# A change to a kernel

A Trainium2 kernel in Tile. Each change is traced through the code before it is run; then its result is given, and at the end why.

## The inputs

From the reference program:

~~~python
D_MODEL = 1024
BATCH = 1
SEQ = 1024
DEPTH = 1
CTX_LEN = 256
GRID_W = 64
N_MOD = 6
D_FF = 4 * D_MODEL
CHUNK = 64
NORM_EPS = 1e-6
HY_C = D_MODEL // 4
HY_ORDER = 2
HY_SHORT = 3
HY_EMB = 33
HY_FH = 64
HY_DECAY_TARGET = 1e-2
HY_FAST_PCT = 0.3
HY_SLOW_PCT = 1.5
GLA_H = 4
GLA_VW = 3 * D_MODEL // 8
GLA_KW = GLA_VW // 2
GLA_DK = GLA_KW // GLA_H
GLA_DV = GLA_VW // GLA_H
GLA_RANK = 16
GLA_TAU = 16.0
GDN_H = 4
GDN_W = 3 * D_MODEL // 8
GDN_D = GDN_W // GDN_H
GDN_SHORT = 7
D_MIX = HY_C + GLA_VW + GDN_W
HY_IN = 3 * HY_C
GLA_IN = 2 * GLA_KW + 2 * GLA_VW + 2 * GLA_RANK
GDN_IN = 4 * GDN_W + 4 * GDN_H
IN_SIZES = (HY_IN, GLA_IN, GDN_IN)
N_IN = HY_IN + GLA_IN + GDN_IN
F32 = jnp.float32
DEPTH_2 = 2
ATT_HEADS = 8
ATT_KV_HEADS = 2
ATT_HEAD_DIM = 64
ATT_WIDTH = ATT_HEADS * ATT_HEAD_DIM
KV_WIDTH = ATT_KV_HEADS * ATT_HEAD_DIM
WINDOW = 128
BLOCK = 128
ROPE_BASE = 10000.0
M_HEADS = 4
M_HEAD_DIM = 128
M_WIDTH = M_HEADS * M_HEAD_DIM
CONV_K = 5
CHUNK_2 = 128
N_DIR = 2
def setup_inputs(seed=0):
    out = dict(first_inputs(seed))
    for name, value in second_inputs(seed + 1).items():
        if name != "x":
            out[name + "_2"] = value
    return out
def setup_inputs(seed=0):
    import zlib
    import numpy as np
    out = dict(_drawn_inputs(seed))
    spreads = {}
    factors = {'hy_conv_b': 2.907,
     'hy_sin_freq': 2.827,
     'gla_b_a': 8.0,
     'gla_norm_g': 4.985,
     'gdn_norm_g': 4.729,
     'b_ada_2': 6.131,
     'norm_g_2': 8.0,
     'conv_b_2': 64.0,
     'sink_2': 8.0,
     'head_g_2': 8.0,
     'final_g_2': 8.17}
    for name, (base, spread) in spreads.items():
        noise = np.random.default_rng([zlib.crc32(name.encode()), seed]).standard_normal(out[name].shape)
        drawn = base * np.exp(spread * noise) if base else spread * noise
        out[name] = __import__('jax').numpy.asarray(drawn.astype(out[name].dtype))
    for name, factor in factors.items():
        out[name] = (out[name] * factor).astype(out[name].dtype)
    return out
~~~

## The kernel

This version passes the check below. Parts that the changes do not touch are left out, as marked.

~~~python
import math
from contextlib import ExitStack, contextmanager
from itertools import chain
import numpy as np
import concourse.bass as bass
import concourse.tile as tile
from concourse import mybir
F32 = mybir.dt.float32
F32R = mybir.dt.float32r
BF16 = mybir.dt.bfloat16
U32 = mybir.dt.uint32
AF = mybir.ActivationFunctionType
# ... lines 13 to 16 left out
D = 1024
T = 1024
CT = 256
TT = T + CT
KT = 8
# ... lines 22 to 82 left out
    for nm, ok in (("sF", j < i), ("sB", j > i)):
# ... lines 84 to 121 left out
def rope_tables():
# ... lines 123 to 125 left out
    inv = (np.float32(10000.0) ** (-np.arange(0, 32, 2, dtype=np.float32) / np.float32(32))).astype(np.float32)
# ... lines 127 to 135 left out
class Builder:
    def __init__(self, tc, A, offs, es):
        self.tc, self.nc, self.A, self.es = tc, tc.nc, A, es
# ... lines 139 to 141 left out
        self.cst = es.enter_context(tc.tile_pool(name="cst", bufs=1, reuse_waits="tile"))
        self.wp = es.enter_context(tc.tile_pool(name="wp", bufs=2, reuse_waits="tile"))
        self.dr = es.enter_context(tc.tile_pool(name="dr", bufs=1, space=DRAM))
# ... lines 145 to 178 left out
    def pool(self, es, name, bufs=1, side=None, psum=False):
        kw = dict(space=PSUM) if psum else {}
        return es.enter_context(self.tc.tile_pool(name=self.nm(name), bufs=bufs, side=side, reuse_waits="tile", **kw))
    def tiler(self, pool):
        return lambda tag, bufs, shape, dt=F32: pool.tile(list(shape), dt, name=self.nm(tag), tag=tag, bufs=bufs)
    def nm(self, s):
        self.uid += 1
        return f"{s}_{self.uid}"
    def const(self, name, shape, dt=F32):
        return self.cst.tile(shape, dt, name=name, tag=name)
    def dram(self, name, shape, dt=F32):
        return self.dr.tile(shape, dt, name=name, tag=name)
    def small(self, shape, tag, bufs=2, dt=F32):
        return self.sm.tile(shape, dt, name=self.nm(tag), tag=tag, bufs=bufs)
    @contextmanager
    def smalls(self, side=None, pool=None):
        with ExitStack() as es:
            old = getattr(self, "sm", None)
            self.sm = pool or self.pool(es, "sm", 2, side)
            yield
            self.sm = old
    @contextmanager
    def psums(self, side=None, **tags):
        with ExitStack() as es:
            old = dict(getattr(self, "pools", {}))
            self.pools = dict(old, **{t: self.pool(es, "ps" + t, n, side, True) for t, n in tags.items()})
            yield
            self.pools = old
    def ps(self, tag="px"):
        return self.pools[tag].tile([128, 512], F32, name=self.nm(tag), tag=tag)
    def mm(self, out, a, b, start=True, stop=True):
        self.nc.tensor.matmul(out, a, b, start=start, stop=stop)
# ... lines 211 to 223 left out
        (eng or self.nc.vector).tensor_scalar(out=out, in0=in0, scalar1=s1, scalar2=s2, op0=op0, **kw)
    def gcopy(self, out, in_):
        self.ts(out, in_, 1.0, ALU.mult, 0.0, ALU.add, eng=self.nc.gpsimd)
# ... lines 227 to 239 left out
    def silu(self, out, x, tmp, eng=None):
        self.sigm(tmp, x)
        (eng or self.nc.vector).tensor_mul(out=out, in0=x, in1=tmp)
# ... lines 243 to 249 left out
    def w_raw(self, i):
        tag = ("wr", "wh", "wl")[i % 3]
        return self.wp.tile([128, 1024], F32, name=self.nm("wm"), tag=tag, bufs=self.WBUFS[tag])
# ... lines 253 to 256 left out
    WBUFS = {"wr": 2, "wh": 2, "wl": 2}
    def w_split(self, raw, src=None, leng=None):
        hi, lo = (self.wp.tile(list(raw.shape), F32R, name=self.nm(t), tag=t, bufs=self.WBUFS[t]) for t in ("wh", "wl"))
        self.split(raw, hi, lo, leng=leng or self.wleng)
        return hi, lo
    def w_tile(self, shape):
        return self.wp.tile(list(shape), F32, name=self.nm("wr"), tag="wr", bufs=self.WBUFS["wr"])
    def mod_cols(self, w, b, sv, dst, tile, hook):
        nc, nv = self.nc, sv.shape[2]
        acc = [self.small([128, 1024], f"ma{v}", 1) for v in range(nv)]
        p = self.ps()
        for k in range(KT):
            for h in range(2):
                raw = tile(2 * k + h)
                nc.sync.dma_start(out=raw, in_=w[k * 128 : (k + 1) * 128, h * 1024 : h * 1024 + 1024])
                if h == 0:
                    for j in range(8):
                        c0 = (k * 8 + j) * nv
                        self.mm(p[:, c0 : c0 + nv], raw[:, j * 128 : (j + 1) * 128], sv[:, k, :])
                    continue
                cv = lambda v: sv[:, k, v : v + 1]
                if k == 0:
                    self.ts(acc[0], raw, cv(0), ALU.mult)
                else:
                    self.stt(acc[0], raw, cv(0), acc[0], ALU.mult, ALU.add)
                if nv > 1 and k == 0:
                    self.act(acc[1], raw, AF.Copy, scale=cv(1))
                elif nv > 1:
                    self.act(raw, raw, AF.Copy, scale=cv(1))
                    nc.gpsimd.tensor_add(out=acc[1], in0=acc[1], in1=raw)
            hook(k)
        p2 = self.ps()
        pv = p[:, : KT * 8 * nv].rearrange("p (k j v) -> p v j k", v=nv, k=KT)
        for v in range(nv):
            nc.vector.reduce_sum(dst[:, v, 0:8], pv[:, v], axis=AX.X)
            for j in range(8):
                self.mm(p2[:, v * 8 + j : v * 8 + j + 1], acc[v][:, j * 128 : (j + 1) * 128], self.ones[:, 0:1])
        nc.vector.tensor_copy(out=dst[:, :, 8:16], in_=p2[:, : nv * 8].rearrange("p (v j) -> p v j", v=nv))
        nc.vector.tensor_add(out=dst, in0=dst, in1=b.unsqueeze(1).broadcast_to([128, nv, 16]))
    def shift_scale(self, m, v, g, gs):
        self.stt(gs, m[:, v, 8:16], 1.0, g, ALU.add, ALU.mult)
# ... lines 298 to 303 stand in the diff
            nc.sync.dma_start(out=raw, in_=w[k * 128 : (k + 1) * 128, :])
            for v in range(nv):
                cv = cvs[v][:, k : k + 1]
                if v == 0 and eng == "dve":
                    if k == 0:
                        self.ts(acc[0], raw, cv, ALU.mult)
                    else:
                        self.stt(acc[0], raw, cv, acc[0], ALU.mult, ALU.add)
                elif k == 0:
                    self.act(acc[v], raw, AF.Copy, scale=cv)
                else:
                    self.act(raw, raw, AF.Copy, scale=cv)
                    nc.gpsimd.tensor_add(out=acc[v], in0=acc[v], in1=raw)
            yield
        p = self.ps()
        for v in range(nv):
            for j in range(8):
                self.mm(p[:, v * 8 + j : v * 8 + j + 1], acc[v][:, j * 128 : (j + 1) * 128], self.ones[:, 0:1])
        for v in range(nv):
            nc.vector.tensor_add(out=outs[v], in0=p[:, v * 8 : v * 8 + 8], in1=b)
        yield
    def col_row(self, name, col):
# ... lines 326 to 329 left out
        row = self.dram(name, [1, D])
# ... lines 331 to 336 left out
    def norm_T(self, tl, x_dram, n_tiles, gs, sh, xT, col0, bufs=5, group=4):
        for g0 in range(0, n_tiles, group):
            xs = []
            for t in range(g0, min(g0 + group, n_tiles)):
                x = tl("nx", bufs, (128, D))
                self.nc.sync.dma_start(out=x, in_=x_dram[t * 128 : (t + 1) * 128, :])
                self.rms_scale(tl, x)
                xs.append(x)
            self.norm_cols(tl, xs, gs, sh, xT, col0 + g0 * 128)
    def rms_scale(self, tl, x, g=None):
        ss, rs, tm = (self.small([128, 1], n, 3) for n in ("nss", "nrs", "ntm"))
        self.act(tl(*self.JUNK, (128, D), BF16), x, AF.Square, accum_out=ss)
        self.ts(ss, ss, 1.0 / D, ALU.mult, EPS, ALU.add)
# ... lines 350 to 354 left out
    def norm_cols(self, tl, xs, gs, sh, xT, c0, heng="dve"):
        n = len(xs) * 128
        for k in range(KT):
            p = self.ps()
            for i, xn in enumerate(xs):
# ... lines 360 to 363 left out
    def w_unit(self, w, m, leng=None):
        raw = self.w_tile([128, KT, m])
        self.nc.sync.dma_start(out=raw, in_=w.rearrange("(k p) n -> p k n", p=128))
        return self.w_split(raw, leng=leng)
    def proj(self, w, m, xT, segs, evac):
        hi, lo = self.w_unit(w, m)
        for c0, n in segs:
            p = self.ps("pm")
            for k in range(KT):
                self.mm3(p[:m, :n], (hi[:, k, :], lo[:, k, :]), self.cols(xT[k], c0, n), k == 0, k == KT - 1)
# ... lines 374 to 384 left out
    def conv(self, acc, u, taps, segs, bias=None):
        K = taps.shape[1]
        h = K // 2
        lo, hi = segs[0][0], segs[-1][0] + segs[-1][1] * segs[-1][2]
        if bias is None:
# ... lines 390 to 392 left out
        for s0, cnt, ln in segs:
            av = acc[:, s0 : s0 + cnt * ln].rearrange("p (r n) -> p r n", n=ln)
            uv = u[:, s0 : s0 + cnt * ln].rearrange("p (r n) -> p r n", n=ln)
            for j in range(K):
                o = j - h
                if o:
# ... lines 399 to 405 stand in the diff
        V, G = self.nc.vector, self.nc.gpsimd
        q = math.sqrt(0.5)
        a = self.hy_quarters(x)
        e = [EO[:, i].rearrange("p r c -> p (r c)") for i in range(8)]
        b0, b1 = tb
        V.tensor_add(out=b0, in0=a[0], in1=a[2])
        V.tensor_add(out=b1, in0=a[1], in1=a[3])
        V.tensor_add(out=e[0], in0=b0, in1=b1)
        G.tensor_sub(out=e[3], in0=a[3], in1=a[1])
        V.tensor_sub(out=e[1], in0=b0, in1=b1)
        G.tensor_sub(out=e[2], in0=a[0], in1=a[2])
# ... lines 417 to 424 left out
        V = self.nc.vector
# ... lines 426 to 442 left out
        V.tensor_add(out=Ya[:, 0], in0=Er, in1=P[:, 0])
        V.tensor_add(out=Ya[:, 1], in0=Ei, in1=P[:, 1])
        V.tensor_sub(out=Yb[:, 0], in0=Er, in1=P[:, 0])
        V.tensor_sub(out=Yb[:, 1], in0=P[:, 1], in1=Ei)
# ... lines 447 to 463 left out
    def hy_hidden(self, tl):
        nc, A, V = self.nc, self.A, self.nc.vector
        h, w3c = tl("h", 1, (128, 512)), tl("w3c", 1, (128, 2, 2, 256))
        with self.smalls(), ExitStack() as es:
            t1 = self.tiler(self.pool(es, "hyf1"))
# ... lines 469 to 478 left out
            for li, dst in ((0, a0), (1, h)):
# ... lines 480 to 485 left out
                self.act(dst, p, AF.Identity, scale=freq[:, li : li + 1], bias=fb[:, li : li + 1])
                self.sin(dst, n)
                if li == 0:
                    yield
            w3v = w3.rearrange("p (o d c) -> p o d c", o=2, d=2)
            V.tensor_add(out=w3c[:, :, 0], in0=w3v[:, :, 0], in1=w3v[:, :, 1])
            V.tensor_sub(out=w3c[:, :, 1], in0=w3v[:, :, 0], in1=w3v[:, :, 1])
# ... lines 493 to 503 stand in the diff
            flat = lambda t: t.rearrange("p r c -> p (r c)")
            for o in range(2):
                for j in range(2):
                    seq = tl("sq", 1, (128, 8, 256))
                    for t in range(0, 8, 2):
# ... lines 509 to 524 left out
                    for k in (0, 4, 2, 1, 3):
# ... lines 526 to 544 left out
                        for k1, Y in self.hy_pair(k, Ep, None if k in (0, 4) else Ip, yt, lambda: tl("P", 1, (128, 2, 256))):
                            p = self.ps()[:, 0:256]
                            C, S, Sn = self.hy_table(tl, k1, 0)
                            one = k1 in (0, 8)
                            self.mm(p, Sn if j else C, Y[:, 0], True, one)
                            if not one:
                                self.mm(p, C if j else S, Y[:, 1], False, True)
# ... lines 552 to 557 stand in the diff
        EO = tl("EO", 1, (128, 8, 2, 256))
        self.hy_fwd4(x, EO, [tl("Y", 3, (128, 512)) for _ in range(2)])
        G.tensor_mul(out=x, in0=x, in1=self.r["hy_d"][:, o * 256 : o * 256 + 256].unsqueeze(1).broadcast_to([128, 8, 256]))
        seq, rest, pend = [], [(0, 2), (1, 2), (2, 2), (3, 2), (4, 1)], []
        def front():
            if not pend:
                k, n = rest.pop(0)
# ... lines 565 to 571 stand in the diff
            if k == 0:
                self.mm(pv[:, 0], C, Y[:, 0], True, True)
                self.mm(pv[:, 1], Sn, Y[:, 0], True, True)
            else:
                self.mm(pv, C, Y, True, False)
                self.mm(pv[:, 0], S, Y[:, 1], False, False)
                self.mm(pv[:, 1], Sn, Y[:, 0], False, True)
            seq.append(dict(k=k, k1=k1, f=f, pv=pv))
        def mid(c):
            t1, t2, pv, f = tl("t1", 3, H), tl("t2", 1, H), c["pv"], c["f"]
            V.tensor_mul(out=t1, in0=pv, in1=f[:, 0:1].broadcast_to([128, 2, 256]))
            V.tensor_mul(out=t2, in0=pv, in1=f[:, 1:2].broadcast_to([128, 2, 256]))
# ... lines 584 to 586 left out
        def back(c, first):
# ... lines 588 to 598 left out
            if first:
                c["z"] = tl("P", NP, H)
                n = 1 if c["k"] == 0 else 2
                self.act(c["z"][:, :n], pv[:, :n], AF.Copy)
        def combine(k, Z):
            if k == 0:
                V.tensor_add(out=EO[:, 0, 0], in0=Z[1][:, 0], in1=Z[0][:, 0])
                V.tensor_sub(out=EO[:, 0, 1], in0=Z[0][:, 0], in1=Z[1][:, 0])
            elif k == 4:
                self.act(EO[:, 1, 0], Z[0][:, 0], AF.Copy)
                self.act(EO[:, 1, 1], Z[0][:, 1], AF.Copy, scale=-1.0)
            else:
                c, s = math.cos(math.pi * k / 8), math.sin(math.pi * k / 8)
                r, i = self.EOI[k]
                Za, Zb = Z
# ... lines 614 to 635 left out
        V.tensor_add(out=b0, in0=e[0], in1=e[1])
        V.tensor_sub(out=b1, in0=e[0], in1=e[1])
        V.tensor_add(out=a[0], in0=a[0], in1=b0)
        G.tensor_add(out=a[2], in0=a[2], in1=b0)
        V.tensor_add(out=a[0], in0=a[0], in1=e[2])
        G.tensor_sub(out=a[2], in0=a[2], in1=e[2])
        V.tensor_add(out=b0, in0=e[4], in1=e[5])
        V.tensor_add(out=a[0], in0=a[0], in1=b0)
        V.tensor_sub(out=b0, in0=e[7], in1=e[6])
        V.tensor_add(out=a[2], in0=a[2], in1=b0)
        V.tensor_add(out=e[6], in0=e[6], in1=e[7])
        self.stt(b1, e[6], -q, b1, ALU.mult, ALU.add)
        V.tensor_sub(out=e[4], in0=e[4], in1=e[5])
        self.stt(e[4], e[4], q, e[3], ALU.mult, ALU.subtract)
        V.tensor_add(out=a[1], in0=a[1], in1=b1)
        G.tensor_sub(out=a[3], in0=a[3], in1=e[4])
        V.tensor_add(out=a[1], in0=a[1], in1=e[4])
        G.tensor_add(out=a[3], in0=a[3], in1=b1)
    def gla_mix(self, dr, orows, step):
        nc, V = self.nc, self.nc.vector
# ... lines 656 to 691 left out
        nc, V, ps = self.nc, self.nc.vector, self.ps
# ... lines 693 to 721 left out
    def gla_tasks(self, tl, p, g, qT, kT, vr, b, S, orows):
        nc, V, ps = self.nc, self.nc.vector, self.ps
# ... lines 724 to 772 left out
        def outputs():
# ... lines 774 to 779 left out
            def products():
                for h in range(2):
# ... lines 782 to 788 left out
                    dst = orows[:, g * 4 : g * 4 + 4, (p * 2 + h) * 96 : (p * 2 + h) * 96 + 96]
# ... lines 790 to 792 left out
    def head_norm_out(self, orows, ng, gate, yT, row0, tl, ps, groups=(0, 1)):
        nc, V = self.nc, self.nc.vector
# ... lines 795 to 806 left out
        for g in groups:
            gs = slice(g * 512, g * 512 + 512)
            for i0, m in ((0, 2), (2, 1)):
                gt = self.wp.tile([128, 2, 512], F32, name=self.nm("hng"), tag="wl", bufs=2)[:, :m]
                rows = lambda u, r: u[r + i0 * 128 : r + (i0 + m) * 128, gs].rearrange("(i p) t -> p i t", p=128)
# ... lines 812 to 819 left out
        nc, V = self.nc, self.nc.vector
        for i, o in enumerate((t[:, 0], t[:, 1], out)):
            nc.sync.dma_start(out=o, in_=sq[i].rearrange("h (c t) -> (h c) t", t=128))
        V.tensor_add(out=t[:, 0], in0=t[:, 0], in1=t[:, 1])
        V.tensor_add(out=out, in0=out, in1=t[:, 0])
# ... lines 825 to 838 left out
            self.nc.vector.tensor_add(out=gt["G"][:, d], in0=gt["G"][:, d], in1=lq)
# ... lines 840 to 848 left out
    def gdn_gates(self, tl, gd, sk):
        nc, V = self.nc, self.nc.vector
        R = tl("ac", 2, (128, 10, 128))
        aa, bb, g, lb = (R[:40, 2 * i : 2 * i + 2, :] for i in range(4))
        G, lk = self.small([40, 2, 128], "gnG", 1), self.small([40, 128], "gnlk", 1)
        self.gdn_lnorm(sk, lk, R[:40, 8:10])
        for dst, r0 in ((aa, 0), (bb, 8)):
# ... lines 856 to 878 left out
        V.tensor_copy(out=gT, in_=p[:, :160])
        beta = self.small([128, 80], "gnbeta", 1)
# ... lines 881 to 885 left out
        V.tensor_copy(out=G, in_=p[:40, :256].rearrange("p (d t) -> p d t", d=2))
        Gc, nG = self.small([128, 80], "gnGc", 1), self.small([128, 80], "gnnG", 1)
        V.tensor_copy(out=Gc, in_=p[:, 256:336])
        lkc = self.small([128, 40], "gnlkc", 1)
        self.tp(p[:, 336:376], lk)
        V.tensor_copy(out=lkc, in_=p[:, 336:376])
        both = lambda t: t.rearrange("p (d c) -> p d c", d=2)
        lkb = lkc.unsqueeze(1).broadcast_to([128, 2, 40])
        V.tensor_sub(out=both(nG), in0=lkb, in1=both(Gc))
        V.tensor_add(out=lb, in0=lb, in1=G)
        V.tensor_add(out=lb, in0=lb, in1=lk.unsqueeze(1).broadcast_to([40, 2, 128]))
        V.tensor_sub(out=g, in0=lk.unsqueeze(1).broadcast_to([40, 2, 128]), in1=G)
# ... lines 898 to 903 left out
        V.tensor_copy(out=row, in_=p[0:1, :80])
        p = self.ps()
        self.mm(p[:, :80], self.ones[0:1, :], row)
        el, ek, nbg = (self.small([128, 80], n, 1) for n in ("gnel", "gnek", "gnbg"))
        V.tensor_add(out=ek, in0=p[:, :80], in1=nG)
        self.act(ek, ek, AF.Exp)
        self.act(el, p[:, :80], AF.Exp)
        V.tensor_add(out=both(nbg), in0=both(Gc), in1=lkb)
        self.act(nbg, nbg, AF.Exp)
        self.stt(nbg, nbg, -1.0, beta, ALU.mult, ALU.mult)
        return dict(G=G, ra=ra, ng=ng, beta=beta, nbg=nbg, el=el, ek=ek)
    def gdn_U(self, h, kT, gt, tl, ps, Ud):
        nc = self.nc
        Us = [tl("U", 2, (128, 10, 128)) for _ in range(2)]
        C3 = lambda p, n: p[:, : n * 128].rearrange("p (c t) -> p c t", t=128)
        for c0 in range(0, 10, 4):
            n = min(4, 10 - c0)
            for d, U in enumerate(Us):
                p = ps()
                self.gdn_decay(p, gt, "ra", d, h, c0, n, self.gm)
                self.act(U[:, c0 : c0 + n], C3(p, n), AF.Exp)
# ... lines 925 to 928 left out
            for U in Us:
                self.stt(U[:, c0 : c0 + n], U[:, c0 : c0 + n], -1.0, C3(p, n), ALU.mult, ALU.mult)
        for d in range(2):
            nc.gpsimd.dma_start(out=Ud[h, d].rearrange("c j i -> j c i"), in_=Us[d])
    def gdn_inv(self, hp, tl, Ud, Ed):
        nc = self.nc
        UE = []
        for d in range(2):
            U, E = tl(f"iU{d}", 2, (80, 2, 16, 16)), tl(f"iE{d}", 2, (80, 2, 16, 16))
            for hh in range(2):
                for b in range(8):
                    bs = slice(b * 16, b * 16 + 16)
                    nc.sync.dma_start(out=U[b * 10 : b * 10 + 10, hh], in_=Ud[hp * 2 + hh, d, :, bs, bs])
            nc.gpsimd.memset(E, 0.0)
            nc.gpsimd.memset(E.rearrange("p h a b -> p h (a b)")[:, :, ::17], 1.0)
            UE.append((U, E))
        for i in range(15):
            for d in range(2):
                eng = nc.gpsimd if d else nc.vector
                U, E = UE[d]
                m = i if d else 15 - i
                rows = slice(0, m) if d == 0 else slice(m + 1, 16)
                cols = slice(m, 16) if d == 0 else slice(0, m + 1)
                nr, ncl = rows.stop - rows.start, cols.stop - cols.start
                t = tl(f"it{d}", 1, (80, 2, 72))[:, :, : nr * ncl].rearrange("p h (a b) -> p h a b", b=ncl)
                shape = [80, 2, nr, ncl]
                eng.tensor_mul(out=t, in0=U[:, :, rows, m : m + 1].broadcast_to(shape), in1=E[:, :, m : m + 1, cols].broadcast_to(shape))
                eng.tensor_add(out=E[:, :, rows, cols], in0=E[:, :, rows, cols], in1=t)
        for d in range(2):
            for hh in range(2):
# ... lines 959 to 986 stand in the diff
            a, b = 2 * pr, 2 * pr + 1
            prs.append((blk(a), blk(b)) if d == 0 else (blk(b), blk(a)))
        for Rb, Cb in prs:
            for c in range(10):
# ... lines 991 to 1002 stand in the diff
        for c in range(10):
            self.mm(pd[Cb, c], E[Cb, c, Cb], Z[Cb, c, 0:32])
# ... lines 1005 to 1022 stand in the diff
            self.act(dst[:, c0 : c0 + 5], p[:, :480].rearrange("p (c d) -> p c d", d=96), AF.Copy)
    def gdn_pre(self, dr, gt):
        nc = self.nc
        Ud, Ed = (self.dr_gdn[n] for n in ("U", "E"))
        with ExitStack() as es:
            tl = self.tiler(self.pool(es, "gdnp"))
            for hp in range(2):
                for h in (2 * hp, 2 * hp + 1):
                    kT = tl("k", 1, (96, TT))
                    nc.sync.dma_start(out=kT, in_=dr["k"][h * 96 : h * 96 + 96])
                    self.gdn_U(h, kT, gt, tl, self.ps, Ud)
                self.gdn_inv(hp, tl, Ud, Ed)
        with ExitStack() as es:
            tl = self.tiler(self.pool(es, "gdne"))
            Es = [tl(f"E{d}", 1, (128, 10, 128)) for d in range(2)]
            D1 = [tl("D1", 2, (128, 10, 64)) for _ in range(2)]
            Ec = [tl("Ec", 2, (128, 10, 32)) for _ in range(2)]
            for t in Es + D1 + Ec:
                nc.gpsimd.memset(t, 0.0)
# ... lines 1042 to 1065 stand in the diff
                        for i in range(n):
                            self.mm(p[:96, i * 128 : i * 128 + 128], nk[:, c0 + i], E[:, c0 + i])
                        self.act(G[:, c0 : c0 + n], p[:96, : n * 128].rearrange("p (c t) -> p c t", t=128), AF.Copy)
                    nc.gpsimd.dma_start(out=dr["GT"][h, d], in_=G)
    def gdn_scan(self, dr, gt, orows):
        with ExitStack() as es:
            tl = self.tiler(self.pool(es, "gdn"))
            lanes = [self.gdn_lane(tl, dr, gt, orows, hs) for hs in ((0, 2), (1, 3))]
            for _ in range(6):
                next(lanes[0])
            while lanes:
                for g in list(lanes):
                    if next(g, 0) == 0:
                        lanes.remove(g)
    def gdn_lane(self, tl, dr, gt, orows, heads):
        nc, V = self.nc, self.nc.vector
        C3 = lambda t: t.rearrange("p (c t) -> p c t", t=128)
        ps = self.ps
        pair = lambda: ps()[:, :192].rearrange("p (d e) -> p d e", d=2)
        orders = [self.fwd_order(0), self.fwd_order(1)]
        for h in heads:
            kT, qT = tl("k", 1, (96, TT)), tl("st", 2, (96, T))
            nc.sync.dma_start(out=kT, in_=dr["k"][h * 96 : h * 96 + 96])
            nc.sync.dma_start(out=qT, in_=dr["q"][h * 96 : h * 96 + 96])
            yield 1
            kw = tl("kw", 2, (128, 20, 96))
            self.gdn_rows(kT, kw[:, 10:20])
            for d in range(2):
                f = gt["ek"][:, d * 40 + h * 10 : d * 40 + h * 10 + 10].unsqueeze(2).broadcast_to([128, 10, 96])
                nc.gpsimd.tensor_mul(out=kw[:, d * 10 : d * 10 + 10], in0=kw[:, 10:20], in1=f)
            yield 1
            at, qs = [], []
            for d in range(2):
                a, q = tl("at", 4, (128, 8, 128)), tl("qs", 4, (96, T))
                for c0 in (0, 4):
                    p = ps()
                    self.gdn_decay(p, gt, "rg", d, h, 2 + c0, 4, self.wmask)
                    self.act(a[:, c0 : c0 + 4], C3(p), AF.Exp)
                    p = ps()
                    for i in range(4):
                        self.gdn_row(p[:96, i * 128 : i * 128 + 128], gt["rg"][d], h * 10 + 2 + c0 + i, True, True)
                    self.act(q[:, c0 * 128 : c0 * 128 + 512], p[:96], AF.Exp)
                nc.gpsimd.tensor_mul(out=q, in0=q, in1=qT)
                at.append(a)
                qs.append(q)
                yield 1
# ... lines 1112 to 1121 left out
            for step in range(10):
                cs = [orders[d][step] for d in range(2)]
                W, G = tl("W", 4, (128, 2, 96)), tl("G", 3, (96, 2, 128))
# ... lines 1125 to 1144 left out
                if step >= 2:
# ... lines 1146 to 1151 left out
                    dst = orows[:, min(l) : max(l) + 1 : max(l) - min(l), hc]
# ... lines 1153 to 1159 left out
    def w_unit_pad(self, parts, m, leng=None):
        nc = self.nc
        raw = self.w_tile([128, KT, m])
        if sum(w.shape[1] for _, w in parts) < m:
            nc.gpsimd.memset(raw, 0.0)
        for c0, w in parts:
            nc.sync.dma_start(out=raw[:, :, c0 : c0 + w.shape[1]], in_=w.rearrange("(k p) n -> p k n", p=128))
        return self.w_split(raw, leng=leng)
    def rows_from_T(self, u, dst, t0, nt, w=128):
        for c0 in range(t0, t0 + nt, 4):
# ... lines 1170 to 1174 left out
    def norm1(self, es, xT, other):
        A = self.A
        with self.smalls(), ExitStack() as e2:
# ... lines 1178 to 1186 left out
            raw = lambda i: self.w_raw(i) if i < 6 else tl("nx", 10, (128, D))
# ... lines 1188 to 1217 left out
        nc, A, G0 = self.nc, self.A, self.GLA0
# ... lines 1219 to 1277 left out
        for c0, n in segs:
# ... lines 1279 to 1282 left out
    def hy_mix(self, F, hy, yT, tl):
        nc, V = self.nc, self.nc.vector
        if True:
            rows = lambda t: t.rearrange("(n p) c -> p n c", p=128)
# ... lines 1287 to 1305 left out
    def row_bc(self, t, src):
        self.nc.sync.dma_start(out=t, in_=src.broadcast_to([128, D]))
        return t
    def out_rows(self, tl, wo, ks, yT, tiles, done, xr_tile, pause=1):
        nc, V = self.nc, self.nc.vector
        for i, (t, src, gate) in enumerate(tiles):
# ... lines 1312 to 1314 left out
            for j, z in zip(runs, runs[1:]):
                nc.sync.dma_start(out=cf[:, j:z], in_=yT[ks[j] * 128 : (ks[z - 1] + 1) * 128, t * 128 : t * 128 + 128].rearrange("(i p) t -> p i t", p=128))
            self.split(cf, *c, leng=nc.gpsimd)
            cs = {k: [u[:, j, :] for u in c] for j, k in enumerate(ks)}
            xr = xr_tile(i)
            nc.sync.dma_start(out=xr, in_=src)
            for hf in range(2):
                fs = slice(hf * 512, hf * 512 + 512)
                p = self.ps("pm")
                for k in ks:
                    if k != ks[0]:
                        yield
                    self.mm3(p, cs[k], (wo[k][0][:, fs], wo[k][1][:, fs]), k == ks[0], k == ks[-1])
                if gate is None:
# ... lines 1329 to 1335 left out
                for _ in range(pause):
                    yield
    def wo_tile(self, tl, w, k, leng=None, gate=None):
        raw = self.w_tile((128, D))
        hi, lo = (tl(f"wo{k}", 2, (128, D), F32R) for _ in range(2))
        self.nc.sync.dma_start(out=raw, in_=w[k * 128 : k * 128 + 128, :])
        if gate is not None:
# ... lines 1343 to 1358 stand in the diff
        for l in range(2):
            for v in range(2):
                md[l][v].update({nm: self.const(f"m2{nm}{l}{v}", [128, 8]) for nm in ("sh", "sc", "gc")})
            for j, nm in enumerate(("sh", "sc", "gc")):
                nv = 1 if nm == "gc" and l else 2
                yield from self.mod_block(tl, A["w_ada_2"][l][:, j * D : j * D + D], self.c[f"b_ada_{l}"][:, j * 8 : j * 8 + 8],
# ... lines 1365 to 1370 left out
    def mlp(self, m, x1, x2, xT, xp, ey, ctx, es, rest):
        nc, A, V = self.nc, self.A, self.nc.vector
        md = [[{}, {}], [{}, {}]]
        NF, F = 2, 32
        with es, self.tc.using_default_side("right"):
            pools = [self.tiler(self.pool(es, n)) for n in ("mo", "mw", "mm")]
            tl = lambda tag, bufs, shape=(128, D), dt=F32: pools[1 if tag[0] in "wg" else 2](tag, bufs, shape, dt)
            es.enter_context(self.smalls())
# ... lines 1379 to 1381 left out
            def hidden(fs):
                us, ms, w2 = [], [], []
                for f in fs:
                    us.append(self.w_unit(A["w_mlp1"][0][:, f * 128 : f * 128 + 128], 128))
                    ms.append((tl("mh", 3, dt=F32R), tl("ml", 3, dt=F32R)))
                def evac(mh, ml):
                    def f(p, c0, n):
                        r = tl("mr_", 2, (128, 512))
                        self.act(r, p, AF.Relu)
                        nc.gpsimd.tensor_mul(out=r, in0=r, in1=r)
                        self.split(r, mh[:, c0 : c0 + n], ml[:, c0 : c0 + n])
                    return f
                ends = fs[0] == 0 or fs[-1] == F - 1
# ... lines 1395 to 1398 left out
                if fs[0] == 0:
                    for _ in rest:
                        pass
                if fs[-1] < F - 1:
                    for i, h in order[2:]:
                        unit(i, h)
                for f in fs:
                    raw = self.w_tile((128, D))
# ... lines 1407 to 1443 left out
            for f0 in range(0, F, NF):
# ... lines 1445 to 1463 left out
                npool = self.tiler(self.pool(es, "n2", side="left"))
                nl = lambda tag, *a: tl("mr_", 2, (128, D), BF16) if tag == "or" else self.w_tile((128, D)) if tag == "nx" else npool(tag, *a)
                self.norm_T(nl, ctx, 2, md[0][1]["gs"], md[0][1]["sh"], new, 0, 2, 2)
                gf = self.row_bc(pools[0]("gf", 1, (128, D)), A["final_norm_g"])
                for t in range(8):
                    if t == 4:
                        next(h)
# ... lines 1471 to 1475 left out
    def block1(self, x3, ey):
        nc, V = self.nc, self.nc.vector
        yT = self.dram("yT", [D, T])
        x1 = self.dram("x1", [T, D])
        F = self.dram("hyF", [2, 9, 128, 512])
        dr = {
            "gdn_q": self.dram("gdn_q", [384, T]), "gdn_k": self.dram("gdn_k", [384, TT]), "gdn_v": self.dram("gdn_v", [384, TT]),
            "gdn_sq": self.dram("gdn_sq", [3, 4, TT]), "gdn_sk": self.dram("gdn_sk", [3, 4, TT]), "gdn_g": self.dram("gdn_g", [16, TT]),
            "gdn_W": self.dram("gdn_W", [4, 2, 128, 10, 96]), "gdn_GT": self.dram("gdn_GT", [4, 2, 96, 10, 128]),
            "gla_q": self.dram("gla_q", [192, T]), "gla_k": self.dram("gla_k", [192, TT]),
            "gla_log": self.dram("gla_log", [2, 2, 128, TT]), "gla_v": self.dram("gla_v", [TT, 384]),
# ... lines 1487 to 1489 left out
        self.dr_gdn = {"U": self.dram("gdnU", [4, 2, 10, 128, 128]), "E": self.dram("gdnEd", [4, 2, 8, 10, 16, 16])}
        sub = lambda pre: {k[4:]: v for k, v in dr.items() if k.startswith(pre)}
        right = lambda: self.tc.using_default_side("right")
        with ExitStack() as e1:
            kp = self.pool(e1, "k1")
            self.load_consts(kp, "consts1")
            self.gm = kp.tile([128, 296], F32R, name="gm", tag="gm", bufs=1)
# ... lines 1497 to 1501 left out
            with ExitStack() as e2:
                e2.enter_context(self.psums(pm=3, px=2))
                bp, ec = self.tiler(self.pool(e2, "b1x")), ExitStack()
                cp = self.tiler(self.pool(ec, "b1c", side="right"))
                xT = self.xT_tiles([(cp, 0, CT), (bp, CT, T)])
                with right(), self.psums(px=3), ExitStack() as e3:
                    with ExitStack() as e4:
                        hidden = self.hy_hidden(self.tiler(self.pool(e4, "hyh")))
# ... lines 1510 to 1516 stand in the diff
                self.wleng = nc.gpsimd
                self.proj1_log(dr, xT, tl)
                for i in range(3):
                    self.proj1_gdn(dr, xT, tl, i, "k")
                with self.smalls(pool=gg):
                    gt = self.gdn_gates(tl, dr["gdn_g"], dr["gdn_sk"])
# ... lines 1523 to 1529 left out
                with right(), self.psums(px=3):
                    self.gdn_pre(sub("gdn_"), gt)
# ... lines 1532 to 1535 left out
                with self.smalls(pool=gg):
                    self.gdn_qrow(gt, dr["gdn_sq"])
# ... lines 1538 to 1541 left out
            with right(), ExitStack() as er:
                er.enter_context(self.psums(px=3))
                op = self.pool(er, "ord")
                orows = op.tile([128, 8, 384], F32, name="orowsd")
                with self.smalls():
                    self.gdn_scan(sub("gdn_"), gt, orows)
                for _ in self.head_norm_out(orows, self.c["gdn_ng"], dr["gdn_gate"], yT, 640, self.tiler(op), self.ps):
                    pass
# ... lines 1550 to 1566 stand in the diff
                with right():
                    eq.enter_context(self.psums(pm=3))
                    pm = self.pools["pm"]
                    eB.enter_context(self.smalls())
                    ol, lB, lA = (self.tiler(self.pool(e, n)) for e, n in ((eB, "o1"), (eB, "o1b"), (eA, "o1a")))
                wo = {}
                x_part = self.dram("xp", [T, D])
                rows = lambda u, t: u[t * 128 : t * 128 + 128, :]
                KA, KB = (0, 1, 5, 6, 7), (2, 3, 4)
                def part():
                    g1 = self.row_bc(self.wp.tile([128, D], F32, name="g1", tag="wh", bufs=2), m["g1"])
                    for k in KA + KB:
                        wo[k] = self.wo_tile(lA if k in KA else lB, self.A["w_out"][0], k, gate=g1)
                    yield
                    store = lambda i, xr: nc.gpsimd.dma_start(out=rows(x_part, i), in_=xr)
                    yield from self.out_rows(ol, wo, KA, yT, [(t, rows(self.A["x"], t), None) for t in range(8)], store, lambda i: ol("xr", 2, (128, D)))
                fill = part()
                hn = [None, None]
                op = self.pool(es, "orl")
                orows = op.tile([128, 8, 384], F32, name="orowsl")
                norm = lambda g: self.head_norm_out(orows, self.c["gla_ng"], dr["gla_gate"], yT, 256, self.tiler(op), self.ps, (g,))
                def step(p, i):
                    if p == 1:
                        n = self.FILL(i)
                        for _ in range(n):
                            next(fill, None)
                        if i == 12:
                            hn[0] = norm(0)
                            next(hn[0])
                        if i == 14:
                            for _ in hn[0]:
                                pass
                with self.smalls():
                    self.gla_mix(sub("gla_"), orows, step)
                hn[1] = norm(1)
                next(hn[1])
                for _ in fill:
                    pass
                for _ in hn[1]:
                    pass
# ... lines 1607 to 1609 left out
        self.pools = dict(self.pools, pm=pm)
        eq.enter_context(self.psums(px=5))
# ... lines 1612 to 1614 left out
        def done(i, xr):
            nc.gpsimd.dma_start(out=rows(x1, i), in_=xr)
            self.rms_scale(ol, xr)
            waiting.append(xr)
# ... lines 1619 to 1623 left out
        for _ in self.out_rows(ol, wo, KB, yT, tiles, done, lambda i: xl("xr", 4, (128, D)) if i & 2 else ol("xr", 2, (128, D))):
# ... lines 1625 to 1631 left out
    def xT_pools(self, es, side="left", names=("xa", "xb")):
# ... lines 1633 to 1645 left out
    def mlstm_gates(self, bp, G, l):
# ... lines 1647 to 1652 left out
        for dst, r0 in ((ii, 0), (ff, 8)):
# ... lines 1654 to 1670 left out
        src, dst = cr, cm
        for s in (1, 2, 4, 8, 16, 32, 64):
# ... lines 1673 to 1676 left out
            src, dst = dst, (ca if dst is cm else cm)
# ... lines 1678 to 1726 left out
        for nm, src in (("c", cr), ("em", em), ("wi", wi)):
# ... lines 1728 to 1739 left out
        nc, V = self.nc, self.nc.vector
# ... lines 1741 to 1751 left out
        for c0 in range(c_lo, 10, 4):
# ... lines 1753 to 1797 left out
    def layer2(self, l, md, xT, ex, x_in, x_out):
        nc, A, V = self.nc, self.A, self.nc.vector
        last = l == 1
        side, other = ("right", "left") if l == 0 else ("left", "right")
# ... lines 1802 to 1815 left out
        with ed, ExitStack() as eu:
            ep = ExitStack()
            ep.enter_context(self.psums("left", pm=3, px=5))
            ue = self.tiler(self.pool(eu, "ue"))
            with ExitStack() as em:
# ... lines 1821 to 1823 left out
                G = tl("u", 2)
# ... lines 1825 to 1936 left out
            for gk in range(2):
                raw = al("hi", 2, (128, TT))
# ... lines 1939 to 1953 left out
            rows = lambda u, t: u[t * 128 : t * 128 + 128, :]
# ... lines 1955 to 2039 left out
    def attention(self, al, pa, tiles, kA, kB, vr, qd, saz, yT, sink, nsink, step, more):
        nc, V = self.nc, self.nc.vector
# ... lines 2042 to 2055 left out
        def scores(b, pr, i2):
            gk, odd = pr // 2, pr % 2
            k0, nw, qs, t = b["k0"], b["nw"], b["qs"], b["t"]
            W = nw * 128
# ... lines 2060 to 2101 left out
        def finish(b):
# ... lines 2103 to 2114 left out
            rows = lambda u: u[0:512, b["tok"]].rearrange("(i p) t -> p i t", p=128)
# ... lines 2116 to 2170 left out
    A = {n: nc.dram_tensor("in_" + n, a.shape, mybir.dt.from_np(a.dtype), kind="ExternalInput").ap() for n, a in arrays.items()}
# ... lines 2172 to 2177 left out
~~~

## The check

Each version is built for the chip and then run in the instruction-level simulator with its race detector on. The run must end, and the outputs must be finite and agree with the reference within bounds. A version can fail by a data race, a semaphore race, a deadlock, NaN or inf, wrong values, a read of memory that it has not written, or a refusal by the build. The simulator fills memory that was never written with NaN and refuses most reads of bytes that still belong to an earlier tile. Tile gives a tile its slot at its first write; tiles of one tag take their slots in the order in which the code first writes them, while other ready work may be reordered; a deadlock over slots is found when the kernel is built.

## Change 1, to the kernel above

~~~diff
--- before.py
+++ after.py
@@ -298,6 +298,15 @@
         return gs, m[:, v, 0:8]
     def mod_block(self, tl, w, b, cvs, outs, eng="dve"):
         nc, nv = self.nc, len(cvs)
+        if eng == "pe":
+            for k in range(KT):
+                raw, p = tl("mr", 2, (128, D)), self.ps()
+                nc.sync.dma_start(out=raw, in_=w[k * 128 : (k + 1) * 128, :])
+                for j in range(8):
+                    self.mm(p[:, j : j + 1], raw[:, j * 128 : (j + 1) * 128], cvs[0][:, k : k + 1])
+                nc.vector.tensor_add(out=outs[0], in0=p[:, :8], in1=outs[0] if k else b)
+                yield
+            return
         acc = [tl(f"ma{v}", 1, (128, D)) for v in range(nv)]
         for k in range(KT):
             raw = tl("mr", 2, (128, D))
@@ -399,7 +408,7 @@
                     a, b = max(0, -o), ln - max(0, o)
                     self.stt(av[:, :, a:b], uv[:, :, a + o : b + o], taps[:, j : j + 1], av[:, :, a:b], ALU.mult, ALU.add)
     def hy_table(self, tl, k1, inv):
-        t = tl("TI" if inv else "TF", 2, (128, 384))
+        t = tl("TI" if inv else "TF", 3, (128, 384))
         self.nc.sync.dma_start(out=t, in_=self.A["dft"][:, 2 * k1 + inv])
         return [t[:, i * 128 : i * 128 + 128] for i in range(3)]
     def hy_fwd4(self, x, EO, tb):
@@ -493,11 +502,13 @@
         self.hyd = self.dram("hyh", [128, 512]), self.dram("hyw", [128, 2, 2, 256])
         for d, t in zip(self.hyd, (h, w3c)):
             nc.gpsimd.dma_start(out=d, in_=t)
-    def hy_filters(self, F):
+    def hy_filters(self, F, other):
         nc, A, V = self.nc, self.A, self.nc.vector
         q = math.sqrt(0.5)
         with ExitStack() as es:
             tl = self.tiler(self.pool(es, "hyf"))
+            es.enter_context(self.smalls())
+            other = other(tl)
             h, w3c = tl("h", 1, (128, 512)), tl("w3c", 1, (128, 2, 2, 256))
             for d, t in zip(self.hyd, (h, w3c)):
                 nc.sync.dma_start(out=t, in_=d)
@@ -552,6 +563,9 @@
                             f = tl("f", 2, (128, 256))
                             self.act(f, p, AF.Copy, scale=(1.0 if k1 in (0, 8) else 2.0) / 2048)
                             nc.gpsimd.dma_start(out=F[o, k1, :, j * 256 : j * 256 + 256], in_=f)
+                            next(other, None)
+            for _ in other:
+                pass
     def hy_conv(self, o, F, x, tl, ps):
         nc, V, G = self.nc, self.nc.vector, self.nc.gpsimd
         H, NP = (128, 2, 256), 4
@@ -565,7 +579,7 @@
                 pl = (EO[:, 0], None) if k == 0 else (EO[:, 1], None) if k == 4 else [EO[:, i] for i in self.EOI[k]]
                 pend.extend((k, k1, Y) for k1, Y in self.hy_pair(k, *pl, lambda: tl("Y", 3, H), lambda: tl("P", NP, H)))
             k, k1, Y = pend.pop(0)
-            f = tl("f", 2, H)
+            f = tl("f", 3, H)
             nc.sync.dma_start(out=f, in_=F[o, k1].rearrange("p (d c) -> p d c", d=2))
             C, S, Sn = self.hy_table(tl, k1, 0)
             pv = self.ps().rearrange("p (d c) -> p d c", d=2)
@@ -959,28 +973,34 @@
                 nc.gpsimd.dma_start(out=Ed[hp * 2 + hh, d].rearrange("b c j i -> (b c) j i"), in_=UE[d][1][:, hh])
     def gdn_E(self, h, d, tl, ps, Ud, Ed, E, D1, Ec):
         nc, V = self.nc, self.nc.vector
-        U = tl("U", 2, (128, 10, 128))
+        U = tl("U", 3, (128, 10, 128))
         nc.sync.dma_start(out=U, in_=Ud[h, d].rearrange("c j i -> j c i"))
         blk = lambda b: slice(b * 32, b * 32 + 32)
         v32 = lambda p: p[:, :320].rearrange("p (c t) -> p c t", t=32)
         flat = lambda t: t.rearrange("p c t -> p (c t)")
         for b in range(8):
             nc.sync.dma_start(out=Ec[b * 16 : b * 16 + 16, :, b % 2 * 16 : b % 2 * 16 + 16], in_=Ed[h, d, b].rearrange("c j i -> j c i"))
-        D16, Zc, E32, D0 = (tl(n, 2, (128, 10, 32)) for n in ("D0", "Z", "Z", "D0"))
+        D16 = tl(f"D{d}", 1, (128, 10, 32))
         V.transpose(flat(D16), flat(Ec))
-        pz, pe = v32(ps()), v32(ps())
+        yield
+        pz = v32(ps())
         for c in range(10):
             for b in range(4):
                 self.mm(pz[blk(b), c], U[blk(b), c, blk(b)], D16[blk(b), c])
+        Zc = tl(f"z{d}", 1, (128, 10, 32))
         V.tensor_mul(out=Zc, in0=pz, in1=self.k["dF" if d == 0 else "dB"].unsqueeze(1).broadcast_to([128, 10, 32]))
+        yield
+        pe = v32(ps())
         for c in range(10):
             for b in range(4):
                 self.mm(pe[blk(b), c], Zc[blk(b), c], Ec[blk(b), c])
+        E32, D0 = tl(f"z{d}", 1, (128, 10, 32)), tl(f"D{d}", 1, (128, 10, 32))
         V.tensor_add(out=E32, in0=pe, in1=Ec)
         V.transpose(flat(D0), flat(E32))
         for b in range(4):
             self.act(E[blk(b), :, blk(b)], E32[blk(b)], AF.Copy)
-        Z = tl("Z", 2, (128, 10, 64))
+        yield
+        Z = tl(f"Z{d}", 1, (128, 10, 64))
         pz = v32(ps())
         prs = []
         for pr in range(2):
@@ -991,12 +1011,8 @@
                 self.mm(pz[Cb, c], U[Rb, c, Cb], D0[Rb, c])
         for Rb, Cb in prs:
             self.act(Z[Cb, :, 0:32], pz[Cb], AF.Copy)
+        yield
         pe, pd = v32(ps()), v32(ps())
-        for Rb, Cb in prs:
-            for c in range(10):
-                self.mm(pe[Rb, c], Z[Cb, c, 0:32], E[Cb, c, Cb])
-        for Rb, Cb in prs:
-            V.tensor_copy(out=E[Rb, :, Cb], in_=pe[Rb])
         Rb, Cb = prs[0] if d == 0 else prs[1]
         off = Rb.start // 64 * 64
         sub = lambda s: slice(s.start - off, s.stop - off)
@@ -1005,18 +1021,27 @@
         self.act(D1[Cb, :, sub(Rb)], pd[Cb], AF.Copy)
         self.act(D1[Rb, :, sub(Rb)], D0[Rb], AF.Copy)
         self.act(D1[Cb, :, sub(Cb)], D0[Cb], AF.Copy)
+        for Rb, Cb in prs:
+            for c in range(10):
+                self.mm(pe[Rb, c], Z[Cb, c, 0:32], E[Cb, c, Cb])
+        for Rb, Cb in prs:
+            V.tensor_copy(out=E[Rb, :, Cb], in_=pe[Rb])
+        yield
         R64, C64 = (slice(0, 64), slice(64, 128)) if d == 0 else (slice(64, 128), slice(0, 64))
+        Z = tl(f"Z{d}", 1, (128, 10, 64))
         for c0 in (0, 5):
             pz = ps()[:, :320].rearrange("p (c t) -> p c t", t=64)
             for c in range(5):
                 self.mm(pz[C64, c], U[R64, c0 + c, C64], D1[R64, c0 + c])
             self.act(Z[C64, c0 : c0 + 5], pz[C64], AF.Copy)
+        yield
+        for c0 in (0, 5):
             pe = ps()[:, :320].rearrange("p (c t) -> p c t", t=64)
             for c in range(5):
                 self.mm(pe[R64, c], Z[C64, c0 + c], E[C64, c0 + c, C64])
             V.tensor_copy(out=E[R64, c0 : c0 + 5, C64], in_=pe[R64])
     def gdn_rows(self, src, dst):
-        for c0 in range(0, 10, 5):
+        for c0 in range(0, dst.shape[1], 5):
             p = self.ps()
             for i in range(5):
                 self.tp(p[:, i * 96 : i * 96 + 96], src[:, (c0 + i) * 128 : (c0 + i + 1) * 128])
@@ -1042,24 +1067,33 @@
             for h in range(4):
                 rows = []
                 for n in "kv":
-                    t, r = tl("st", 2, (96, TT)), tl("r" + n, 1, (128, 10, 96))
-                    nc.sync.dma_start(out=t, in_=dr[n][h * 96 : h * 96 + 96])
-                    self.gdn_rows(t, r)
+                    r = tl("r" + n, 1, (128, 10, 96))
+                    for c0 in (0, 5):
+                        t = tl("st", 2, (96, 640))
+                        nc.sync.dma_start(out=t, in_=dr[n][h * 96 : h * 96 + 96, c0 * 128 : c0 * 128 + 640])
+                        self.gdn_rows(t, r[:, c0 : c0 + 5])
                     rows.append(r)
+                inv = [self.gdn_E(h, d, tl, self.ps, Ud, Ed, Es[d], D1[d], Ec[d]) for d in range(2)]
+                for e in inv:
+                    next(e)
+                scaled = []
                 for d in range(2):
+                    f = lambda n: gt[n][:, d * 40 + h * 10 : d * 40 + h * 10 + 10].unsqueeze(2).broadcast_to([128, 10, 96])
+                    nk, W = rows if d else [tl(n, 1, (128, 10, 96)) for n in ("nk", "W")]
+                    nc.gpsimd.tensor_mul(out=W, in0=rows[1], in1=f("beta"))
+                    nc.gpsimd.tensor_mul(out=nk, in0=rows[0], in1=f("nbg"))
+                    scaled.append((nk, W))
+                for _ in zip(*inv):
+                    pass
+                for d, (nk, W) in enumerate(scaled):
                     E = Es[d]
-                    f = lambda n: gt[n][:, d * 40 + h * 10 : d * 40 + h * 10 + 10].unsqueeze(2).broadcast_to([128, 10, 96])
-                    nk, W = tl("nk", 1, (128, 10, 96)), tl("W", 2, (128, 10, 96))
-                    nc.gpsimd.tensor_mul(out=nk, in0=rows[0], in1=f("nbg"))
-                    nc.gpsimd.tensor_mul(out=W, in0=rows[1], in1=f("beta"))
-                    self.gdn_E(h, d, tl, self.ps, Ud, Ed, E, D1[d], Ec[d])
-                    G = tl("G", 1, (96, 10, 128))
                     for c0 in range(0, 10, 5):
                         p = self.ps()
                         for i in range(5):
                             self.mm(p[:, i * 96 : i * 96 + 96], E[:, c0 + i], W[:, c0 + i])
                         self.act(W[:, c0 : c0 + 5], p[:, :480].rearrange("p (c d) -> p c d", d=96), AF.Copy)
                     nc.gpsimd.dma_start(out=dr["W"][h, d], in_=W)
+                    G = tl("G", 1, (96, 10, 128))
                     for c0 in range(0, 10, 4):
                         n = min(4, 10 - c0)
                         p = self.ps()
@@ -1343,16 +1377,13 @@
             self.nc.gpsimd.tensor_mul(out=raw, in0=raw, in1=gate)
         self.split(raw, hi, lo, leng=leng)
         return hi, lo
-    def mods1(self, tl):
+    def mods1(self, tl, m):
         A, c = self.A, self.sc["cc"][:, :, 0]
-        m = {}
         for j, nm in ((2, "g1"), (4, "sc2"), (3, "sh2"), (5, "g2")):
             t = self.const(nm, [128, 8])
-            for _ in self.mod_block(tl, A["w_mod"][0][:, j * D : j * D + D], self.c["b_mod"][:, j * 8 : j * 8 + 8], [c], [t], "pool"):
-                pass
+            yield from self.mod_block(tl, A["w_mod"][0][:, j * D : j * D + D], self.c["b_mod"][:, j * 8 : j * 8 + 8], [c], [t], "pe")
             m[nm] = self.col_row(nm + "row", t) if nm[0] == "g" else t
         m["gs2"] = self.gs_cols("gs2", m["sc2"], self.c["norm2_g"])
-        return m
     def mods2(self, tl, md):
         A = self.A
         cs = [self.sc["cc_2"][:, :, v] for v in range(2)]
@@ -1510,7 +1541,8 @@
                         next(hidden)
                         with self.tc.using_default_side("left"):
                             self.norm1(e2, xT, hidden)
-                    self.hy_filters(F)
+                    m = {}
+                    self.hy_filters(F, lambda tl: self.mods1(tl, m))
                 e2.enter_context(self.smalls())
                 pools = {t: self.pool(e2, "m1" + t) for t in ("u", "e", "wa", "ac")}
                 tl = lambda tag, bufs, shape=(128, TT), dt=F32: self.tiler(pools[tag])(tag, bufs, shape, dt)
@@ -1550,17 +1582,11 @@
             egg.close()
             with ExitStack() as es:
                 ep = ExitStack()
-                ep.enter_context(self.psums(px=1))
-                pmod = self.pools
-                ep.enter_context(self.psums(px=4))
+                ep.enter_context(self.psums(px=5))
                 with ExitStack() as eh:
                     hl = self.tiler(self.pool(eh, "hym"))
-                    ml = lambda tag, bufs, shape: self.wp.tile(list(shape), F32, name=self.nm(tag), tag={"mr": "wr", "ma0": "wh"}[tag], bufs=2)
                     eh.enter_context(self.smalls())
                     self.hy_mix(F, dr["hy"], yT, hl)
-                    pmix, self.pools = self.pools, pmod
-                    m = self.mods1(ml)
-                    self.pools = pmix
                 ep.close()
                 es.enter_context(self.psums(pq=2, px=3))
                 eq, eA, eB = (ExitStack() for _ in range(3))
~~~

### Trace

1. The diff, in order.
 - `mod_block`: new branch `eng == "pe"`, with tag `mr` (2 slots of 4 KiB), one px bank per k, and `outs[0]` updated in place.
 - `hy_table`: TF/TI go from 2 to 3 slots.
 - `hy_filters`: takes `other`, opens a `smalls` pool, and advances `other` after each filter store.
 - `hy_conv`: `f` goes from 2 to 3 slots.
 - `gdn_E`: becomes a generator. U gets 3 slots, and D16/D0 use tag `f"D{d}"`, Zc/E32 use `f"z{d}"`, and Z uses `f"Z{d}"`, one slot each. The E update moves behind the D1 copies.
 - `gdn_rows`: loop bound is `dst.shape[1]`.
 - `gdn_pre`: halves `st`, scales d=1 in place in `rows`, and interleaves both directions through `zip(*inv)`.
 - `mods1`: becomes a generator that fills `m`.
 - `block1`: passes `mods1` to `hy_filters`; psums px=5 replaces 1+4.

2. `mod_block` with "pe". For k=0, `self.mm(p[:, j : j + 1], raw[...], cvs[0][:, k : k + 1])` runs j=0..7, each starting and stopping in its own column. Per the Trainium skill's PSUM page, a first matmul clears bits and not data, so column 0 survives the start of column 1; nothing accumulates in PSUM. The add then gives `outs[0] = p + b`. At k=3 and k=7 it is `p + outs[0]`, a same-index in-place add with one PSUM input. Operands are fp32, 128x128 by 128x1, and the sum over k is complete.

3. Does `other` finish? The k values (0, 4, 2, 1, 3) yield k1 = 0..8, nine values, times 2 for o and 2 for j, so 36 calls. `mods1` yields 4 x 8 = 32 times, and `for _ in other: pass` drains any rest. `m` is therefore full before `m["g1"]` is read. Its px tile is allocated and consumed inside one advance, after the filter's own `p` was read by `self.act(f, p, ...)`; no open group is held. The body of `col_row` is partly left out.

4. The extra slots for TF, TI and `f` relax waits. px=5 equals the former 1+4 banks.

5. `gdn_rows`. In the scan, `kw[:, 10:20]` has shape[1]=10, giving c0 = 0 and 5 as before. In `gdn_pre`, `r[:, c0 : c0 + 5]` has shape[1]=5, a single trip reading columns 0..639 of the 640-wide `st`. Indices fit.

6. Scaling. d=0 reads rows[1] into W and rows[0] into nk. d=1 then takes `nk, W = rows`, so each is multiplied onto itself, after the d=0 reads. Tile orders those reads before the overwrite. The values are right.

7. Slots in the `gdne` pool for z and Z. Zc's last readers are the pe matmuls, which precede E32's first write in `V.tensor_add(out=E32, in0=pe, in1=Ec)`. The first Z's last readers are the pe matmuls before the fifth yield, and the second Z is first written after it. Both one-slot tags turn over inside their own direction.

8. Slots for `f"D{d}"`. With d=0 the tag is "D0". D16 is read by the pz matmuls, then D0 is written by `V.transpose(flat(D0), flat(E32))`. That closes for direction 0.

9. With d=1, `f"D{d}"` evaluates to "D1". Is that name in use in the same pool? `gdn_pre` makes `D1 = [tl("D1", 2, (128, 10, 64)) for _ in range(2)]` with the same `tl`, and that `tl` is what goes into `self.gdn_E(h, d, tl, ...)`. So tag "D1" has two slots, and both are taken at first write by `for t in Es + D1 + Ec: nc.gpsimd.memset(t, 0.0)`.

10. When are those two slots given back? D1[0] and D1[1] are written in every head by `self.act(D1[Cb, :, sub(Rb)], pd[Cb], AF.Copy)` and read by `self.mm(pz[C64, c], U[R64, c0 + c, C64], D1[R64, c0 + c])`, up to h=3. A release depends on all accessors of the tile, so neither slot frees before the h=3 matmuls.

11. The first trip h=0, d=1: `V.transpose(flat(D16), flat(Ec))` is the first write of a third tile of tag "D1". It must wait for D1[0] or D1[1] to be released.
 - D1[1]'s later accesses belong to the same direction-1 chain: D16 → pz → Zc → pe → E32 → D0 → pd → D1[1]. It cannot be released before D16 exists.
 - D1[0] needs its h=1..3 uses. Those read D0 and U of later heads, whose first writes of `st`, `rk` and `rv` wait on head 0's use of those rows. Head 0's d=1 products use them through E[1], which depends on D16. D1[0] cannot be released either.

 The wait closes on itself on every schedule. Asking for 1 buffer here against 2 at the allocation adds no slot: even counted as two, both are occupied.

12. Remaining place: `for _ in zip(*inv): pass`. `gdn_E` has six yields and a last section after the sixth. The initial `next(e)` uses the first, and zip trips 1 to 5 use the others. On the sixth trip zip advances inv[0], which runs its last section and raises StopIteration; zip stops there and never advances inv[1]. So direction 1 never issues `V.tensor_copy(out=E[R64, c0 : c0 + 5, C64], in_=pe[R64])`. Its off-diagonal 64x64 block stays at the memset zeros, and the d=1 W and GT are finite but wrong. This fault shows only if the program is ever built and run.

13. The reordered pe and pd. E[Cb, c, Cb] is written before the third yield, and pe now runs after the D1 copies. D1 takes D0 and pd, not the changed E, so the move keeps the values.

14. Ranking. Two certain faults stand: the "D1" tag shared with persistent tiles, and the dropped tail of direction 1. The slot cycle is met when the kernel is built, before any number is computed. A builder check on the differing buffer counts is possible, but no printed line shows one. The forecast is a slot deadlock, with wrong values behind it.

Verdict before the run: it deadlocks (chance of passing: 2 in 100).

### Result

The version was refused by the build.

~~~text
AssertionError: In a pool, same tags must have the same bufs, align_bytes and offset, but bufs 1 != 2 or align_bytes 32 != 32 or offset None != None for D1
  line 1563, in block1: self.gdn_pre(sub("gdn_"), gt)
  line 1078, in gdn_pre: next(e)
  line 983, in gdn_E: D16 = tl(f"D{d}", 1, (128, 10, 32))
  line 183, in <lambda>: return lambda tag, bufs, shape, dt=F32: pool.tile(list(shape), dt, name=self.nm(tag), tag=tag, bufs=bufs)
~~~

## Trying a fix

Step 9 found it: in direction 1 `f"D{d}"` becomes "D1". The message's `bufs 1` is D16's request at line 983, `2` the allocation in `gdn_pre`. A separate tag is needed. Step 12's loop that drops direction 1's tail is mended too.

~~~diff
--- before.py
+++ after.py
@@ -981,5 +981,5 @@
         for b in range(8):
             nc.sync.dma_start(out=Ec[b * 16 : b * 16 + 16, :, b % 2 * 16 : b % 2 * 16 + 16], in_=Ed[h, d, b].rearrange("c j i -> j c i"))
-        D16 = tl(f"D{d}", 1, (128, 10, 32))
+        D16 = tl(f"d{d}", 1, (128, 10, 32))
         V.transpose(flat(D16), flat(Ec))
         yield
@@ -995,5 +995,5 @@
             for b in range(4):
                 self.mm(pe[blk(b), c], Zc[blk(b), c], Ec[blk(b), c])
-        E32, D0 = tl(f"z{d}", 1, (128, 10, 32)), tl(f"D{d}", 1, (128, 10, 32))
+        E32, D0 = tl(f"z{d}", 1, (128, 10, 32)), tl(f"d{d}", 1, (128, 10, 32))
         V.tensor_add(out=E32, in0=pe, in1=Ec)
         V.transpose(flat(D0), flat(E32))
@@ -1084,5 +1084,5 @@
                     nc.gpsimd.tensor_mul(out=nk, in0=rows[0], in1=f("nbg"))
                     scaled.append((nk, W))
-                for _ in zip(*inv):
+                for _ in chain(zip(*inv), *inv):
                     pass
                 for d, (nk, W) in enumerate(scaled):
~~~

Tags "d0" and "d1" are used nowhere else in `gdne`, and D16's readers precede D0's write. `chain` drains direction 1 after `zip` stops, before E is used. The printed `gdne` tiles total 69,120 bytes per partition against 70,400 before the change. The added slots in the `hyf` and `hym` pools, and the left-out body of `col_row` running inside `hy_filters`, remain the risk; passing is likelier than not. Chance of passing: 77 in 100.

The patched version passed the check.

The run confirms that the patched version builds and passes the check; it was not run on a chip. The new tag cures the collision, where equal counts alone would still put scratch and persistent tiles in one set of slots. The sentence "A separate tag is needed" is too strict: a count of 3 in all three calls for the tag "D1" (D16, D0 and the allocation in `gdn_pre`) would leave one slot beyond the two persistent tiles (not run). The `chain` hunk keeps the alternation and gives up no part of the change, but neither hunk was run alone, so the lost tail of direction 1 is not proven by a run.

## Why change 1 failed

In a pool, a tag stands for one set of slots with one buffer count, and the build compares the counts in the `pool.tile` call itself, before any slot is assigned. Before the change D16 and D0 used the literal tag "D0" in both directions, so no scratch tile could take the name of the persistent tiles. Raising the scratch count to match would leave three tiles competing for two slots (not run).

On a chip. The build refuses this version, so no program exists and nothing reaches a chip.

The trace in hindsight. Step 9 found the collision, and step 11 went wrong with it: "Asking for 1 buffer here against 2 at the allocation adds no slot" assumes that two counts under one tag are accepted until slots are assigned. Step 14's "The slot cycle is met when the kernel is built" is false for the same reason: the build stops at the unequal counts first. The trace named the right tag, and the verdict the wrong kind of failure.

The slot cycle of steps 10 and 11 was never reached and is not run. Step 11 also gives a wrong reason for holding D1[0]: `gdn_E` of a later head reads no `st`, `rk` or `rv` tile. What would hold it is the px tag: its tiles are first written in code order, and direction 0's `pe` comes after direction 1's `pz` for h=0, whose matmuls need D16.

Step 12 holds on recount.

To carry over. When a change builds tags from an f-string, expand it for each index and compare the name and the `bufs` count with every other tile of that pool. Unequal counts under one tag of a pool and, by the message, an unequal `align_bytes` or `offset` are refused at the `tile()` call, before any question of slots arises.
